# A change to a kernel

A Trainium2 kernel in Tile. Each change is traced through the code before it is run; then its result is given, and at the end why.

## The inputs

From the reference program:

~~~python
D_MODEL = 1024
BATCH = 1
SEQ = 256
DEPTH = 2
GRID_W = 64
CTX_LEN = 256
N_EVEN = (DEPTH + 1) // 2
N_ODD = DEPTH // 2
C_HYENA = D_MODEL // 2
C_NA = D_MODEL - C_HYENA
NA_HEAD_DIM = 32
NA_HEADS = C_NA // NA_HEAD_DIM
NA_WIN_R = 8
NA_WIN_C = 16
NA_QB = 16
NA_BAND = NA_QB + NA_WIN_C
HYENA_ORDER = 2
HYENA_SHORT = 3
HYENA_EMB = 33
HYENA_BANDS = (HYENA_EMB - 1) // 2
HYENA_FILTER_HID = 64
HYENA_FAST_DECAY = 0.3
HYENA_SLOW_DECAY = 1.5
HYENA_TARGET = 1e-2
F_GROUPS = 4
D_FF = 2816
N_EXPERTS = 8
TOP_K = 2
D_FF_EXPERT = 3584
N_MOD = 6
EPS = 1e-6
NEG_INF = -1e30
kernel_name = "hybrid_hyena_natten_fnet_moe_dit"
_drawn_inputs = setup_inputs
def setup_inputs(seed: int = 0) -> dict:
    key = jax.random.key(seed)
    ks = iter(jax.random.split(key, 32))
    f32 = jnp.float32
    D = D_MODEL
    def dense(shape, fan_in):
        return jax.random.normal(next(ks), shape, f32) * (fan_in ** -0.5)
    def small(shape, s):
        return jax.random.normal(next(ks), shape, f32) * s
    return {
        'x': small((BATCH, SEQ, D), 1.0),
        'c': small((BATCH, D), 1.0),
        'ctx': small((BATCH, CTX_LEN, D), 1.0),
        'c_ctx': small((D,), 1.0),
        'w_ada': dense((DEPTH, D, N_MOD * D), D),
        'b_ada': small((DEPTH, N_MOD * D), 0.02),
        'norm_g': 1.0 + small((DEPTH, 2, D), 0.02),
        'w_in': dense((N_EVEN, D, 3 * C_HYENA + 3 * C_NA), D),
        'hy_short_w': dense((N_EVEN, HYENA_SHORT, 3 * C_HYENA), HYENA_SHORT),
        'hy_short_b': small((N_EVEN, 3 * C_HYENA), 0.02),
        'hy_f_w1': dense((N_EVEN, HYENA_EMB, HYENA_FILTER_HID), HYENA_EMB),
        'hy_f_b1': small((N_EVEN, HYENA_FILTER_HID), 0.02),
        'hy_f_w2': dense((N_EVEN, HYENA_FILTER_HID, HYENA_FILTER_HID), HYENA_FILTER_HID),
        'hy_f_b2': small((N_EVEN, HYENA_FILTER_HID), 0.02),
        'hy_f_w3': dense((N_EVEN, HYENA_FILTER_HID, HYENA_ORDER * 2 * C_HYENA), HYENA_FILTER_HID),
        'hy_f_freq': 1.0 + small((N_EVEN, 2, HYENA_FILTER_HID), 0.02),
        'hy_skip': small((N_EVEN, HYENA_ORDER, C_HYENA), 0.5),
        'na_rpb': small((N_EVEN, NA_HEADS, 2 * NA_WIN_R - 1, 2 * NA_WIN_C - 1), 0.1),
        'w_mix_out': dense((N_EVEN, D, D), D),
        'ffn_w1': dense((N_EVEN, D, D_FF), D),
        'ffn_w3': dense((N_EVEN, D, D_FF), D),
        'ffn_w2': dense((N_EVEN, D_FF, D), D_FF),
        'w_fourier': dense((N_ODD, D, D), D),
        'w_router': dense((N_ODD, D, N_EXPERTS), D),
        'b_router': small((N_ODD, N_EXPERTS), 0.01),
        'moe_w1': dense((N_ODD, N_EXPERTS, D, D_FF_EXPERT), D),
        'moe_w3': dense((N_ODD, N_EXPERTS, D, D_FF_EXPERT), D),
        'moe_w2': dense((N_ODD, N_EXPERTS, D_FF_EXPERT, D), D_FF_EXPERT),
        'final_g': 1.0 + small((D,), 0.02),
    }
def setup_inputs(seed=0):
    import zlib
    import numpy as np
    out = dict(_drawn_inputs(seed))
    spreads = {}
    factors = {'hy_short_b': 3.072,
     'hy_f_b1': 3.813,
     'hy_f_b2': 5.358,
     'hy_f_freq': 3.363,
     'na_rpb': 7.129,
     'final_g': 7.531,
     'b_router': 2.876}
    for name, (base, spread) in spreads.items():
        noise = np.random.default_rng([zlib.crc32(name.encode()), seed]).standard_normal(out[name].shape)
        drawn = base * np.exp(spread * noise) if base else spread * noise
        out[name] = __import__('jax').numpy.asarray(drawn.astype(out[name].dtype))
    for name, factor in factors.items():
        out[name] = (out[name] * factor).astype(out[name].dtype)
    return out
~~~

## The kernel

This version passes the check below. Parts that the changes do not touch are left out, as marked.

~~~python
from contextlib import ExitStack
import concourse.bass as bass
import concourse.tile as tile
from concourse import mybir
from concourse._compat import with_exitstack
F32 = mybir.dt.float32
F32R = mybir.dt.float32r
I32 = mybir.dt.int32
AF = mybir.ActivationFunctionType
OP = mybir.AluOpType
AX = mybir.AxisListType
ET = mybir.EngineType
PSUM = bass.MemoryType.PSUM
P = 128
D = 1024
S = 256
ND = D // P
EPS = 1e-6
HEADS = 16
DH = 32
FF = 2816
NE = 8
# ... lines 23 to 29 stand in the diff
def backbone(ctx, tc, x, c, cx, c_ctx, w_ada, b_ada, norm_g, w_in, short_w, short_b,
             f_w1, f_b1, f_w2, f_b2, f_w3, f_freq, skip, rpb, w_mix, ffn1, ffn3, ffn2,
             w_four, w_router, b_router, moe1, moe3, moe2, final_g,
             k_ident, k_jrev, k_feats, k_dft, k_idft, k_decay, k_mask, k_four, k_tri,
             out, dbg=None, stop=None):
    nc = tc.nc
    uid = [0]
    def T(pool, shape, tag, dt=F32, bufs=None):
        uid[0] += 1
        kw = {} if bufs is None else {"bufs": bufs}
        return pool.tile(shape, dt, name=f"{tag}_{uid[0]}", tag=tag, **kw)
    def mkpool(name, bufs=1, side=None, space=None, es=None, reuse="tile"):
# ... lines 42 to 44 left out
        if space is not None:
# ... lines 46 to 48 left out
    ringA = mkpool("ringA", bufs=4)
    ring = [ringA] * 4
    def load(shape, src, eng=None, into=None):
# ... lines 52 to 54 left out
        if into is None:
            pool = ring.pop(0)
            ring.append(pool)
# ... lines 58 to 87 left out
    def mm3(ps, lh, ll, rh, rl, first, last):
        nc.tensor.matmul(ps, lh, rh, start=first, stop=False)
        nc.tensor.matmul(ps, lh, rl, start=False, stop=False)
        last_mm[0] = nc.tensor.matmul(ps, ll, rh, start=False, stop=last).ins
    def split(pool, src, shape, tag, bufs=None, eng=None):
# ... lines 93 to 97 left out
    def ada_first(ps_pool, tps_pool, tag, ttag, pool, between, spare):
        both = T(pool, [P, D], "adacc", bufs=1)
        bt, rows = both[:, 0:512], both[:, 512:D]
# ... lines 101 to 105 left out
        ps = T(ps_pool, [P, 512], tag)
# ... lines 107 to 112 left out
        nc.vector.tensor_add(rows, ps, bt)
        tp = T(tps_pool, [P, 4, P], ttag)
        for b in range(4):
            nc.tensor.transpose(tp[:, b, :], rows[:, b * P:(b + 1) * P], ident)
# ... lines 117 to 120 left out
    def ada_start(l, i, pool, bufs):
        own = row_gate(l, i) and (l, i) != (0, 2) or (l, i) == (1, 5)
        acc = T(fsp if l else wsp, [P, D], "gate5" if l and i == 5 else "gate", bufs=1) if own else T(pool, [P, D], "adacc", bufs=bufs)
        nc.gpsimd.memset(acc, 0.0)
        nc.gpsimd.dma_start(acc[0:1, :], b_ada[l:l + 1, i * D:(i + 1) * D])
        return dict(l=l, i=i, k=0, acc=acc, pool=pool)
    def ada_step(st):
        l, i, k, acc = st["l"], st["i"], st["k"], st["acc"]
        w = load([P, 2, D], w_ada[l, k * P:(k + 2) * P, i * D:(i + 1) * D].rearrange("(k p) f -> p k f", p=P))
        for kk in range(2):
            nc.vector.scalar_tensor_tensor(acc, w[:, kk, :], colA_s[:, k + kk:k + kk + 1], acc, op0=OP.mult, op1=OP.add)
        st["k"] += 2
        return st["k"] == ND
    def ada_sum(st, ps_pool, tag):
        l, i, acc = st["l"], st["i"], st["acc"]
        if not row_gate(l, i):
            ps = T(ps_pool, [P, 512], tag)
            for b in range(ND):
                nc.tensor.matmul(ps[:, b:b + 1], acc[:, b * P:(b + 1) * P], ones[:, 0:1], start=True, stop=True)
            nc.vector.tensor_copy(par(l, i), ps[:, 0:ND])
        else:
            gt = T(wsp, [P, D], "gate", bufs=1) if (l, i) == (0, 2) else acc
            for h in range(2):
                ps = T(ps_pool, [P, 512], tag)
                nc.tensor.matmul(ps, ones, acc[:, h * 512:(h + 1) * 512], start=True, stop=True)
                nc.scalar.copy(gt[:, h * 512:(h + 1) * 512], ps)
            gates[l, i] = gt
    class AdaQueue:
        def __init__(self, todo, pool, ps_pool, tag, after=None, lag=0, bufs=2):
            self.bufs = bufs
            self.todo, self.pool, self.ps, self.tag, self.after = list(todo), pool, ps_pool, tag, after
            self.cur, self.lag, self.wait = None, lag, []
# ... lines 153 to 158 left out
        def step(self):
            self.wait = [(n - 1, st) for n, st in self.wait]
            self.finish(0)
            if self.cur is None:
                if not self.todo:
                    return
                self.cur = ada_start(*self.todo.pop(0), self.pool, self.bufs)
            if ada_step(self.cur):
                self.wait.append((self.lag, self.cur))
                self.cur = None
                self.finish(0)
        def drain(self):
            while self.cur or self.todo:
                self.step()
            self.finish(self.lag)
    def affine(sc, g, name):
        a = T(glob, [P, ND], name)
        nc.vector.scalar_tensor_tensor(a, sc, 1.0, g, op0=OP.add, op1=OP.mult)
        return a
    def normalise(pool, src, tag, bufs=None, out=None, junk=None, rs=None):
        ss = T(pool, [P, 2], tag + "ss")
        rs = T(pool, [P, 2], tag + "rs") if rs is None else rs
        xn = T(pool, [P, 2, D], tag + "xn", bufs=bufs) if out is None else out
        for t in range(2):
            c1 = slice(t, t + 1)
            nc.scalar.activation(xn[:, t, :] if junk is None else junk, src[:, t, :], AF.Square, accum_out=ss[:, c1])
# ... lines 185 to 188 left out
    def hT_split(pool, xn, a, b, hi, lo, off, ps_pool, tag, keep=None, each=None, sub=None):
        for k2 in range(4):
# ... lines 191 to 195 left out
            hf = keep[:, 2 * k2:2 * k2 + 2, :] if keep is not None else T(pool, [P, 2, 2 * P], "hf", bufs=2)
            k = 2 * k2
            nc.scalar.activation(hf[:, 0, :], ps[:, 0, :], AF.Identity, bias=b[:, k:k + 1], scale=a[:, k:k + 1])
            nc.vector.tensor_scalar(hf[:, 1, :], ps[:, 1, :], a[:, k + 1:k + 2], b[:, k + 1:k + 2],
                                    op0=OP.mult, op1=OP.add)
            if hi is not None:
# ... lines 202 to 204 left out
            if each is not None:
                each(k2)
    def dump(name, ap):
        if dbg is not None and name in dbg:
# ... lines 209 to 266 left out
    def early_loads(k):
        if k == 0:
            nc.sync.dma_start(x_sb, x[0].rearrange("(t p) d -> p t d", p=P))
        if k == 2:
            ctx_box.append(load([P, 2, D], cx[0].rearrange("(t p) d -> p t d", p=P)))
# ... lines 272 to 283 left out
    def sin_layer(ps, i, name):
        arg = T(fp, [HID, S], "arg")
        nc.vector.tensor_scalar(arg, ps, colB[:, 2 + i:3 + i], colB[:, i:i + 1], op0=OP.add, op1=OP.mult)
        n = T(fp, [HID, S], "rnd")
        nc.vector.tensor_scalar(n, arg, 0.15915494309189535, MAGIC, op0=OP.mult, op1=OP.add)
        nc.vector.tensor_scalar(n, n, -MAGIC, None, op0=OP.add)
        for cc in TWO_PI:
            nc.vector.scalar_tensor_tensor(arg, n, -cc, arg, op0=OP.mult, op1=OP.add)
# ... lines 292 to 302 left out
    def spectrum(src, i, dst, tmp):
        ps = [T(psB, [P, 512], "b") for _ in range(2)]
# ... lines 305 to 307 left out
    ps = T(psB, [P, 512], "b")
    nc.tensor.matmul(ps[0:HID, 0:S], fw1, feats, start=True, stop=True)
    h1 = sin_layer(ps[0:HID, 0:S], 0, "fh1")
    ps = T(psB, [P, 512], "b")
    nc.tensor.matmul(ps[0:HID, 0:S], fw2, h1, start=True, stop=True)
    h2 = sin_layer(ps[0:HID, 0:S], 1, "fh2")
    def filters(o):
# ... lines 315 to 322 left out
        ab = [T(fp, [P, 2, 512], "ab", bufs=2) for _ in range(2)]
        for t in range(2):
            nc.scalar.activation(ab[t], hr[:, t], AF.Abs)
        nc.gpsimd.tensor_add(ab[0], ab[0], ab[1])
        nc.gpsimd.tensor_add(absum[:, o, :], ab[0][:, 0, :], ab[0][:, 1, :])
        hp = T(fp, [P, 2, 512], "ab", bufs=2)
# ... lines 329 to 338 left out
    sp = mkpool("spare", es=es_sp)
    spare = {k: T(sp, [P, 2048], f"s{k}") for k in (5, 6)}
# ... lines 341 to 360 left out
        ps = T(psA, [P, 512], "a")
# ... lines 362 to 371 left out
        ps = proj(w, m >= 4)
# ... lines 373 to 406 left out
    nc.vector.tensor_scalar(rn2, psn, EPS, None, op0=OP.add)
# ... lines 408 to 424 left out
    def conv_steps(o):
# ... lines 426 to 437 left out
        def times(i):
            A, B, C, E = (box[n] for n in "ABCE")
# ... lines 440 to 453 left out
        def inv(m):
            E, B = box["E"], box["B"]
# ... lines 456 to 594 left out
    def out_proj(src_h, src_l, wsrc, psY):
        acc = [[T(psY, [P, 512], f"y{t}{h}") for h in range(2)] for t in range(2)]
# ... lines 597 to 632 left out
    def two(pool, shape, tag, bufs=None):
        return T(pool, shape, tag + "h", F32R, bufs), T(pool, shape, tag + "l", F32R, bufs)
    def stay(n, ps):
        for _ in range(n):
# ... lines 637 to 656 left out
        ps = T(ps_pool, [P, 512], tag)
        for j in range(n):
            nc.tensor.matmul(ps[32 * j:32 * j + 32, :], ones[:, 0:32], sts[j // 2]["acc"][:, (j % 2) * 512:(j % 2 + 1) * 512],
                             start=True, stop=True, tile_position=(0, 32 * j))
        return sts, ps
    def sum_copy(sts, ps, pool):
        n = 2 * len(sts)
        rows = T(pool, [P, 512], "rows", bufs=2)
# ... lines 665 to 681 left out
    with ExitStack() as es:
# ... lines 683 to 694 left out
        def ada_begin():
            if todo:
                begun.append(ada_start(*todo.pop(0), pp, 2))
        def ada_load():
# ... lines 699 to 703 left out
            for kk in range(2):
                stts.append((w[:, kk, :], k + kk, st))
# ... lines 706 to 710 left out
        def ada_mul(n=1):
            for _ in range(n):
                if stts:
                    w, k, st = stts.pop(0)
                    nc.vector.scalar_tensor_tensor(st["acc"], w, colA_s[:, k:k + 1], st["acc"], op0=OP.mult, op1=OP.add)
                    if k == ND - 1:
                        sums.append((st, step[0]))
        step = [0]
        flips = []
        def ada_sums(lag=2):
            step[0] += 1
# ... lines 722 to 726 left out
            st, at = sums[0]
            if row_gate(st["l"], st["i"]):
                if step[0] > at + 1:
                    ada_sum(sums.pop(0)[0], psT, "t")
                return
            if len(sums) >= 2 and step[0] > sums[1][1] + lag:
                flips.append(sum_copy(*sum_rows([sums.pop(0)[0] for _ in range(2)], psT, "t"), pp))
# ... lines 734 to 741 left out
        def split2(n, eng):
            pool, tag = (wsp, "ws") if n < NU2 - 2 else (pp, "w")
            wsplits[n, 2] = [v.rearrange("p a b -> p (a b)") for v in
                             split(pool, w2tiles[n // 2][:, n % 2, :].rearrange("p (a b) -> p a b", b=P), [P, ND, P], tag,
                                   bufs=None if pool is wsp else 4, eng=eng)]
        def up(n, j, ps):
# ... lines 748 to 755 left out
        def down(n, ts=(0, 1), hs=(0, 1)):
            ah, al = asplits[n]
            wh, wl = wsplits[n, 2]
            for t in ts:
                for h in hs:
                    mm3(acc[t][h], ah[:, t * P:(t + 1) * P], al[:, t * P:(t + 1) * P],
# ... lines 762 to 769 left out
        with ExitStack() as es2:
# ... lines 771 to 797 left out
            acc = [[T(psY, [P, 512], f"y{t}{h}") for h in range(2)] for t in range(2)]
            b2 = par(0, 3)
            flat = [acc[t][h] for t in range(2) for h in range(2)]
# ... lines 801 to 804 left out
            hf = [T(np_, [P, S], "hf", bufs=ND) for _ in range(ND)]
            for n, k in enumerate(KORD + (None, None)):
                if k is not None:
                    if k % 4 < 2:
                        nc.scalar.activation(hf[k], place(k), AF.Identity, bias=b2[:, k:k + 1], scale=a2[:, k:k + 1])
                    else:
                        nc.vector.tensor_scalar(hf[k], place(k), a2[:, k:k + 1], b2[:, k:k + 1], op0=OP.mult, op1=OP.add)
# ... lines 812 to 821 left out
        for n in range(NU2):
            i, fc = divmod(n, 2)
            if fc == 0:
                for _ in range(3 if i in (0, 1, 7, 8, 9, 10) else 2):
                    ada_load()
                if i == 6:
                    nc.gpsimd.dma_start(tri, k_tri)
                    nc.gpsimd.dma_start(wr, w_router[0].rearrange("(k p) e -> p k e", p=P))
                    nc.gpsimd.dma_start(br, bass.AP(tensor=b_router.tensor, offset=b_router.offset, ap=[[0, P], [1, NE]]))
# ... lines 831 to 844 left out
            else:
                up(n, 0, both[0])
# ... lines 847 to 856 left out
            if n:
                up(n, 1, both[1])
# ... lines 859 to 866 left out
            pend.append(n)
            if len(pend) > max(1, n - NU2 + 1 + LAG):
                down(pend.pop(0))
        def ring_two():
            w = ring.pop(0)
            ring.append(w)
            w = T(w, [P, 2048], "w", F32R)
            return w[:, 0:D], w[:, D:2 * D]
        xparts = [ring_two() for _ in range(2)]
        ws = {k: ring_two() for k in KORD[:2]}
        wfour = {}
        for G in range(2):
            rows = w_four[0][4 * G * P:4 * (G + 1) * P, :].rearrange("(k m p) f -> m p k f", m=2, p=P)
            for m in range(2):
                w = load([P, 2, D], rows[m])
# ... lines 882 to 887 left out
        half = four[:, :, P + 1:P + 1 + S]
        ss, rs = T(fsp, [P, 4], "ss"), T(fsp, [P, 2], "rs")
        junk = T(pp, [P, D], "adacc", bufs=2)
        def gate_mul(t, h):
            y = T(pp, [P, 512], "rows", bufs=2)
            nc.vector.tensor_mul(y, acc[t][h], gates[0, 5][:, h * 512:(h + 1) * 512])
# ... lines 894 to 902 left out
        def g_copy(t):
            nc.scalar.mul(grams[t][0], half[:, t, :], rs[:, t:t + 1])
        def g_rest(t):
            nc.vector.scalar_tensor_tensor(grams[t][1], half[:, t, :], rs[:, t:t + 1], grams[t][0].bitcast(F32),
# ... lines 907 to 954 left out
    acc = [[T(psY, [P, 512], f"y{t}{h}") for h in range(2)] for t in range(2)]
    with ExitStack() as es:
        pp = mkpool("four", es=es)
        parts4 = lambda: two(pp, [P, 4, S], "pq", bufs=3)
        pq = [parts4() for _ in range(2)]
# ... lines 960 to 964 left out
        ys = []
# ... lines 966 to 975 left out
        f4 = [T(psF, [P, 512], "f") for _ in range(4)]
        ps1 = [*f4[:2], *acc[0], acc[1][0], *f4[2:], acc[1][1]]
# ... lines 978 to 981 left out
        def stage2(G, m):
# ... lines 983 to 997 left out
            if m == 0:
                ys.append(parts4())
            return *(v[:, m:4:2, :] for v in ys[G]), y
# ... lines 1001 to 1004 left out
        def outs(k, ts=(0, 1), hs=(0, 1)):
            wh, wl = ws[k]
            yh, yl = ys[k // 4]
            for t in ts:
                for h in hs:
                    rows, cols = slice(t * P, (t + 1) * P), slice(h * 512, (h + 1) * 512)
                    mm3(acc[t][h], yh[:, k % 4, rows], yl[:, k % 4, rows], wh[:, cols], wl[:, cols], k == KORD[0], k == KORD[-1])
# ... lines 1012 to 1016 left out
        for k in range(0, ND, 2):
            for kk in range(2):
                stage1(k + kk, 1)
            box.append(evac1(k))
# ... lines 1021 to 1023 left out
        for G in range(2):
            for m in range(2):
                box.append(stage2(G, m))
# ... lines 1027 to 1030 left out
        nc.vector.reduce_sum(wb, wr.rearrange("p k e -> p e k"), axis=AX.X)
# ... lines 1032 to 1042 left out
        lts = [acc[0][t][:, 0:P] for t in range(2)]
        for h in range(2):
            add_rows(0, h, acc[0][h])
# ... lines 1046 to 1051 left out
        def flip_rows(t, kh):
            tps[t, kh] = tp = T(psF, [P, 4, P], "f")
            for k in range(4):
                nc.tensor.transpose(tp[:, k, :], x_sb[:, t, (4 * kh + k) * P:(4 * kh + k + 1) * P], ident)
        outs(KORD[-2], (1,), (0,))
        for kh in range(2):
            flip_rows(0, kh)
# ... lines 1059 to 1061 left out
        add_rows(1, 0, acc[1][0])
        flip_rows(1, 0)
        rms_part(1, 0, ss3, junk)
        add_rows(1, 1, acc[1][1])
        rms_part(1, 1, ss3, junk)
        late = sum_rows([sums.pop(0)[0]], psF, "f")
# ... lines 1068 to 1071 left out
    mp = mkpool("moe")
    iota = T(mp, [P, S], "iota")
    nc.gpsimd.iota(iota, pattern=[[1, S]], base=0, channel_multiplier=0, allow_small_or_imprecise_dtypes=True)
    table = T(mp, [P, 6, NE], "table")
    sorted_ = T(mp, [P, 6, NE], "sorted")
    rank, gate = table[:, 0:2, :], table[:, 2:4, :]
    cnt = T(mp, [1, 3, NE], "cnt", I32)
# ... lines 1079 to 1085 stand in the diff
                                    op0=OP.is_equal, op1=OP.mult)
    def gather(pick, n, hg, bk, khs=(0, 1)):
        for kh in khs:
            ps = bk[kh % len(bk)][:, 0:4 * n].rearrange("p (a b) -> p a b", b=n)
            for k in range(4):
                for t in range(2):
                    nc.tensor.matmul(ps[:, k, :], x_sb[:, t, (4 * kh + k) * P:(4 * kh + k + 1) * P], pick[:, t, 0:n],
                                     start=(t == 0), stop=(t == 1))
            for k in range(4):
                kk = 4 * kh + k
                scale, bias = a4[:, kk:kk + 1], par(1, 3)[:, kk:kk + 1]
                if kh == 0:
                    nc.scalar.activation(hg[:, kk, 0:n], ps[:, k, :], AF.Identity, bias=bias, scale=scale)
                else:
                    nc.vector.tensor_scalar(hg[:, kk, 0:n], ps[:, k, :], scale, bias, op0=OP.mult, op1=OP.add)
    with ExitStack() as es:
# ... lines 1102 to 1104 left out
        def row_parts(t, kh, copy):
            copy(xT[:, t, kh], tps[t, kh])
        def logits(t):
            for kh in range(2):
                for k in range(4):
                    nc.tensor.matmul(lts[t][32 * k:32 * k + NE, :], wa[:, 4 * kh + k, :], xT[:, t, kh, k, :],
                                     start=(kh == 0), stop=(kh == 1), tile_position=(0, 32 * k))
        def logit_rows(t):
# ... lines 1113 to 1116 left out
            nc.vector.scalar_tensor_tensor(lg[:, t, :], ps, rs3[:, t:t + 1], br, op0=OP.mult, op1=OP.add)
# ... lines 1118 to 1120 left out
        late = sum_copy(*late, rp)
# ... lines 1122 to 1127 left out
        sum_cols(*late, psF, "f")
        logit_rows(1)
        stay(6, acc[1][1])
# ... lines 1131 to 1137 left out
        before = tri[:, P + 3 * NE:].rearrange("p (a b) -> p a b", b=NE)
        nc.vector.tensor_tensor(more, more, before.unsqueeze(1).to_broadcast(sq), op=OP.is_gt)
        place = T(rp, [P, 2, NE], "place2")
        nc.vector.reduce_sum(place.rearrange("p a b -> p (a b)"), more.rearrange("p a b c -> p (a b) c"), axis=AX.X)
        sl = T(rp, [P, 2, NE], "sl")
        nc.vector.tensor_scalar(sl, place, 2.0, None, op0=OP.is_lt)
        ps = T(psF, [P, 512], "f")[:, 0:2 * NE]
        nc.tensor.matmul(ps, tri[:, 0:P], sl.rearrange("p a b -> p (a b)"), start=True, stop=False)
        nc.tensor.matmul(ps[:, NE:2 * NE], ones, sl[:, 0, :], start=False, stop=True)
        nc.vector.scalar_tensor_tensor(rank, ps.rearrange("p (a b) -> p a b", b=NE), 1000.0, sl,
                                       op0=OP.add, op1=OP.mult)
        ps = T(psF, [P, 512], "f")[:, 0:NE]
        nc.tensor.matmul(ps, ones, sl[:, 0, :], start=True, stop=False)
        nc.tensor.matmul(ps, ones, sl[:, 1, :], start=False, stop=True)
        stay(2, acc[1][1])
# ... lines 1153 to 1164 stand in the diff
        dv = T(rp, [P, 2, NE], "dv")
        nc.vector.tensor_sub(dv, m2, m1)
        nc.vector.tensor_mul(dv, dv, lg)
        e2 = T(rp, [P, 2, 1], "e2")
        nc.vector.reduce_sum(e2.rearrange("p a b -> p (a b)"), dv, axis=AX.X)
# ... lines 1170 to 1172 left out
        nc.vector.tensor_scalar(g1, e2, 1.0, None, op0=OP.add)
# ... lines 1174 to 1181 left out
        key = T(rp, [P, NE], "key")
        nc.vector.scalar_tensor_tensor(key, table[:, 4, :], float(NE), tri[:, P:P + NE], op0=OP.mult, op1=OP.add)
        sq = [P, NE, NE]
        more = T(rp, sq, "more")
        nc.vector.tensor_tensor(more, key.unsqueeze(1).to_broadcast(sq), key.unsqueeze(2).to_broadcast(sq), op=OP.is_gt)
        place = T(rp, [P, NE], "place")
        nc.vector.reduce_sum(place, more, axis=AX.X)
        nc.vector.tensor_tensor(more, place.unsqueeze(1).to_broadcast(sq),
                                tri[:, P + NE:P + 2 * NE].unsqueeze(2).to_broadcast(sq), op=OP.is_equal)
        sq = [P, 6, NE, NE]
        each = T(rp, sq, "each")
# ... lines 1193 to 1228 stand in the diff
                if most(E_.e) > 64 * u + 32:
                    with tc.If(counts[E_.e] > 64 * u + 32) as arm:
                        fn(E_, u, False)
                    with arm.Else():
# ... lines 1233 to 1249 stand in the diff
        ws = (w1, w3) if b3 else (w3, w1)
        for k in range(ND):
            if half:
                for j in range(4):
                    w = ws[j // 2][k // 4][:, k % 4, (j % 2) * 256:(j % 2) * 256 + 256]
                    ins = nc.tensor.matmul(ps[32 * j:32 * j + 32, 0:256], hg[:, k, 0:32], w,
                                           start=(k == 0), stop=(k == ND - 1), tile_position=(0, 32 * j)).ins
            else:
                for j in range(2):
                    ins = nc.tensor.matmul(ps[64 * j:64 * j + 64, :], hg[:, k, 0:64], ws[j][k // 4][:, k % 4, :],
                                           start=(k == 0), stop=(k == ND - 1), tile_position=(0, 64 * j)).ins
            for fn in at.get(k, ()):
                if manual[0]:
                    fn()
                else:
                    with tc.issue_after(ins):
                        fn()
        nc.scalar.activation(a[b3:b3 + 64, 0:n], ps[b1:b1 + 64, 0:n], AF.Silu)
        nc.vector.tensor_mul(a[b3:b3 + 64, 0:n], a[b3:b3 + 64, 0:n], ps[b3:b3 + 64, 0:n])
    def flip(a, b3, half, dst):
        nb = 2 if half else 4
        tp = fbank[:, 0:256].rearrange("p (a b) -> p a b", b=64)
        for b in range(nb):
            nc.tensor.transpose(tp[:, b, :], a[b3:b3 + 64, b * P:(b + 1) * P], ident[b3:b3 + 64, b3:b3 + 64])
        nc.vector.tensor_copy(dst[:, 0:nb, :], tp[:, 0:nb, :])
    def down_proj(y, aT, u, half, i, w2):
        for f in range(2 if half else 4):
            if half:
                for j in range(4):
                    q, h = j % 2, side(u, j // 2)
                    fc = 2 * q + f
                    nc.tensor.matmul(y[32 * j:32 * j + 32, :], aT[:, f, 32 * q:32 * q + 32],
                                     w2[fc // 2][:, fc % 2, h * 512:(h + 1) * 512],
                                     start=(i == 0 and f == 0), stop=(i == NS - 1 and f == 1),
                                     tile_position=(0, 32 * j))
            else:
                for j in range(2):
                    h = side(u, j)
                    nc.tensor.matmul(y[64 * j:64 * j + 64, :], aT[:, f, :],
                                     w2[f // 2][:, f % 2, h * 512:(h + 1) * 512],
                                     start=(i == 0 and f == 0), stop=(i == NS - 1 and f == 3),
                                     tile_position=(0, 64 * j))
    def collect(y, u, half, dsts, gt):
        for j in range(2):
            h = side(u, j)
            b0 = 64 * j
            dst = dsts[h]
            if gt is not None:
                nc.vector.tensor_mul(dst[b0:b0 + 64, :], y[b0:b0 + 64, :], gt[b0:b0 + 64, h, :])
            else:
                nc.vector.tensor_copy(dst[b0:b0 + 64, :], y[b0:b0 + 64, :])
            if half:
                nc.vector.tensor_add(dst[b0:b0 + 32, :], dst[b0:b0 + 32, :], dst[b0 + 32:b0 + 64, :])
    def weights(E_, u, dst, ps):
        parts = ((0, 0, P), (P, 0, 64)) if u == 0 else ((0, 64 * u, 64), (64, 64 * u, 64))
        n = 2 if u == 0 else 1
        for t in range(2):
            for o, s0, w in parts:
                nc.vector.tensor_scalar(hot[:, o:o + w], iota[:, s0:s0 + w], sorted_[:, t, E_.e:E_.e + 1],
                                        sorted_[:, 2 + t, E_.e:E_.e + 1], op0=OP.is_equal, op1=OP.mult)
            for h in range(n):
                nc.tensor.transpose(ps[:, h * S + t * P:h * S + (t + 1) * P], hot[:, 64 * h:64 * h + P], ident)
        nc.scalar.copy(dst[:, 0:n, :], ps[:, 0:n * S].rearrange("p (a b) -> p a b", b=S))
    def scatter(u, src, y, bk, ts=(0, 1)):
        for t in ts:
            for h in range(2):
                po = bk[(2 * t + h) % len(bk)]
                if u == 0:
                    nc.tensor.matmul(po, src[:, h, t * P:(t + 1) * P], y[:, h, :], start=True, stop=True)
                else:
                    r = slice(64 * h, 64 * h + 64)
                    nc.tensor.matmul(po, src[r, 0, t * P:(t + 1) * P], y[r, :], start=True, stop=True)
# ... lines 1322 to 1328 stand in the diff
                 for h in range(2)] for m in (moe1, moe3)]
# ... lines 1330 to 1448 stand in the diff
        ss = T(fp, [P, 2], "ss")
        for t in range(2):
            c1 = slice(t, t + 1)
            nc.scalar.activation(x_sb[:, t, :], total[:, t, :], AF.Square, accum_out=ss[:, c1])
            nc.scalar.activation(ss[:, c1], ss[:, c1], AF.Sqrt, bias=eps_t, scale=1.0 / D)
# ... lines 1454 to 1456 left out
def constants():
    import numpy as np
    f64 = np.float64
    ident = np.eye(P, dtype=np.float32)
    jrev = np.zeros((P, P), np.float32)
# ... lines 1462 to 1464 left out
    t = np.linspace(0.0, 1.0, S, dtype=np.float32)[:, None]
    bands = np.linspace(1e-4, 15, 16, dtype=np.float32)
    ang = (np.float32(2.0 * np.pi / S) * np.arange(S, dtype=np.float32)[:, None] * bands[None, :]).astype(np.float32)
    feats = np.concatenate([t, np.cos(ang), -np.sin(ang)], axis=-1).astype(np.float32)
    par = np.stack([np.arange(0, S, 2), np.arange(1, S, 2)])
    om = 2 * np.pi * (np.arange(P, dtype=f64) + 0.5) / (2 * S)
    arg = par[:, :, None] * om
    dft = np.stack([np.cos(arg), np.sin(arg)], axis=2).transpose(1, 0, 2, 3)
    idft = np.stack([np.cos(arg), np.sin(arg)], axis=2).transpose(3, 0, 2, 1) / S
    fl = lambda a: np.ascontiguousarray(a.astype(np.float32))
    pk = lambda a: np.ascontiguousarray(a.reshape(2, P, *a.shape[1:]).swapaxes(0, 1).astype(np.float32))
    deltas = np.abs(np.linspace(np.log(1e-2) / 1.5, np.log(1e-2) / 0.3, 512, dtype=np.float32))
    decay = np.exp(-t * deltas[None, :]).astype(np.float32)
    mask = np.zeros((P, 2, 32), np.float32)
    for qc in range(2):
        for p in range(P):
            jb = 2 * qc + p // 64
            q = 16 * jb + 15 - p % 16
            ck = min(max(16 * jb - 8, 0), 32) + np.arange(32)
            cs = min(max(q - 8, 0), 48)
            mask[p, qc] = np.where((ck >= cs) & (ck < cs + 16), 0.0, -1e30)
    kn = np.arange(S)
    a = 2 * np.pi * ((kn[:, None] * kn[None, :]) % S) / S
    four = np.concatenate([np.sin(a[:, P:]), np.sin(a[:, :P]), np.cos(a)], axis=1)
# ... lines 1489 to 1495 stand in the diff
        'hy_f_b1', 'hy_f_w2', 'hy_f_b2', 'hy_f_w3', 'hy_f_freq', 'hy_skip', 'na_rpb', 'w_mix_out', 'ffn_w1',
        'ffn_w3', 'ffn_w2', 'w_fourier', 'w_router', 'b_router', 'moe_w1', 'moe_w3', 'moe_w2', 'final_g']
def kernel(**inputs):
    import numpy as np
    import concourse.bacc as bacc
# ... lines 1501 to 1503 left out
    for name, a in [(n, inputs[n]) for n in _INS] + list(constants().items()):
        a = np.ascontiguousarray(a)
        arrays[f"in_{name}_dram"] = a
        args.append(nc.dram_tensor(f"in_{name}_dram", a.shape, mybir.dt.from_np(a.dtype), kind="ExternalInput").ap())
    args.append(nc.dram_tensor("out_0_dram", (1, S, D), F32, kind="ExternalOutput").ap())
# ... lines 1509 to 1512 left out
~~~

## The check

Each version is built for the chip and then run in the instruction-level simulator with its race detector on. The run must end, and the outputs must be finite and agree with the reference within bounds. A version can fail by a data race, a semaphore race, a deadlock, NaN or inf, wrong values, a read of memory that it has not written, or a refusal by the build. The simulator fills memory that was never written with NaN and refuses most reads of bytes that still belong to an earlier tile. Tile gives a tile its slot at its first write; tiles of one tag take their slots in the order in which the code first writes them, while other ready work may be reordered; a deadlock over slots is found when the kernel is built.

## Change 1, to the kernel above

~~~diff
--- before.py
+++ after.py
@@ -23,7 +23,7 @@
 FE = 3584
 HID = 64
 EMB = 33
-ORDER = (0, 6, 1, 7, 3, 2, 5, 4)
+ORDER = (0, 1, 2, 7, 4, 5, 3, 6)
 MAGIC = 12582912.0
 TWO_PI = (6.28125, 0.0019350051879882812, 3.01992e-07)
 @with_exitstack
@@ -1079,7 +1079,7 @@
     total = T(mp, [P, 2, D], "total")
     nc.gpsimd.memset(total, 0.0)
     spread = T(mp, [P, 2, S], "spread")
-    hg0 = [T(mp, [P, ND, P], f"hg0{b}") for b in range(2)]
+    hgs = [[T(mp, [P, ND, P], f"hg{k}{b}") for b in range(2)] for k in "ab"]
     def one_hot(dst, e, src, s0, n, slots=iota):
         for t in range(2):
             nc.vector.tensor_scalar(dst[:, t, 0:n], slots[:, s0:s0 + n], src[:, t, e:e + 1], rs3[:, t:t + 1],
@@ -1153,12 +1153,14 @@
         iota1k = T(rp, [P, S], "iota1k")
         nc.gpsimd.iota(iota1k, pattern=[[1, S]], base=1000, channel_multiplier=0, allow_small_or_imprecise_dtypes=True)
         one_hot(spread, 0, rank, 0, P, iota1k)
-        nc.vector.tensor_copy(cnt[:, 2, 1:2], ps[0:1, 0:1])
-        gather(spread, P, hg0[0], [acc[1][0], acc[1][1]])
+        nc.vector.tensor_copy(cnt[:, 2, 1:3], ps[0:1, 0:2])
+        gather(spread, P, hgs[0][0], [acc[1][0], acc[1][1]])
         EN = [ET.PE, ET.Activation, ET.DVE]
-        _, counts = nc.values_load_multi_w_load_instructions(cnt[0:1, 2, 1:2], engines=EN, min_val=0, max_val=S)
+        _, counts = nc.values_load_multi_w_load_instructions(cnt[0:1, 2, 1:3], engines=EN, min_val=0, max_val=S)
         nc.vector.tensor_scalar(rank, rank, -1000.0, None, op0=OP.add)
         one_hot(spread[:, :, P:], 0, rank, P, 64)
+        second = hgs[1][1].rearrange("p (t a) b -> p t (a b)", t=2)
+        one_hot(second, 1, rank, 0, P)
         m1, m2 = T(rp, [P, 2, NE], "m1"), T(rp, [P, 2, NE], "m2")
         nc.vector.tensor_scalar(m1, place, 0.0, None, op0=OP.is_equal)
         nc.vector.tensor_sub(m2, sl, m1)
@@ -1193,36 +1195,41 @@
         nc.vector.tensor_tensor(each, table.unsqueeze(2).to_broadcast(sq), more.unsqueeze(1).to_broadcast(sq), op=OP.mult)
         nc.vector.reduce_sum(sorted_.rearrange("p a b -> p (a b)"), each.rearrange("p a b c -> p (a b) c"), axis=AX.X)
         nc.vector.tensor_copy(cnt[:, 0:2, :], sorted_[0:1, 4:6, :])
-        nc.vector.reduce_max(key[0:1, 0:1], sorted_[0:1, 4, :], axis=AX.X)
+        nc.vector.tensor_copy(key[0:1, :], sorted_[0:1, 4, :])
+        nc.vector.tensor_scalar(key[0:1, 1:2], key[0:1, 1:2], 64.0, None, op0=OP.add)
+        nc.vector.reduce_max(key[0:1, 0:1], key[0:1, :], axis=AX.X)
         nc.vector.tensor_copy(cnt[:, 2, 0:1], key[0:1, 0:1])
         dump("rank", rank)
         dump("gate", gate)
     es_pf.close()
     NS = FE // 512
-    NU = 3
     up = mkpool("unit")
     manual = [True]
     psW = mkpool("psW", bufs=1, space=PSUM)
     psYM = mkpool("psYM", bufs=1, space=PSUM)
+    UNITS = (3, 2)
     hg1 = T(up, [P, ND, 64], "hg1")
-    acts = [T(up, [P, 512], f"a{n}") for n in range(2)]
-    actT = [[T(up, [P, 4, 64], f"aT{u}_{j}") for j in range(NS)] for u in range(NU)]
-    ysb0 = T(up, [P, 2, 512], "ysb0")
-    ysb1 = T(up, [P, 512], "ysb1")
-    ys_ps = [T(psYM, [P, 512], f"y{u}") for u in range(NU + 1)]
-    banks = [T(psW, [P, 512], f"w{b}") for b in range(4)]
-    fbank = banks[3]
+    acts = [T(up, [P, 512], f"a{n}") for n in range(3)]
+    actT = [[T(up, [P, 4, 64], f"aT{k}{u}") for u in range(UNITS[k])] for k in range(2)]
+    ysb = [T(up, [P, 2, 512], f"ysb{k}") for k in range(2)]
+    ysb1 = T(up, [P, 512], "ythird")
+    ys_ps = [[T(psYM, [P, 512], f"y{k}{u}") for u in range(UNITS[k])] for k in range(2)]
+    banks = [T(psW, [P, 512], f"w{b}") for b in range(3)]
+    fbank = banks[2]
     hot = T(up, [P, P + 64], "hot")
-    LATE = 64 * NU
     side = lambda u, j: j ^ (u & 1)
-    most = lambda e: S if e == 0 else min(S, 2 * S // ORDER[e])
+    most = lambda e: S if e < 2 else min(S, 2 * S // (ORDER[e] - 1))
     class Expert:
         def __init__(self, e):
-            self.e = e
+            self.e, self.k = e, e % 2
+            self.hg = hgs[self.k][e // 2 % 2]
+            self.aT, self.ys, self.ysb = actT[self.k], ys_ps[self.k], ysb[self.k]
         def rows(self, u):
-            return hg1 if u == 2 else hg0[self.e % 2][:, :, 64 * u:64 * u + 64]
+            return hg1 if u == 2 else self.hg[:, :, 64 * u:64 * u + 64]
+        def act(self, u):
+            return acts[2] if self.k else acts[(u + 1) // 2]
         def low(self, u, i):
-            return 64 * ((self.e * NS + i) % 2 if u == 0 else u % 2)
+            return 64 * ((self.e // 2 * NS + i) % 2 if u == 0 and not self.k else u % 2)
     def extra_units(E_, fn):
         def level(u):
             with tc.If(counts[E_.e] > 64 * u):
@@ -1233,17 +1240,17 @@
                         fn(E_, u, True)
                 else:
                     fn(E_, u, True)
-                if u < NU - 1 and most(E_.e) > 64 * (u + 1):
+                if u < UNITS[E_.k] - 1 and most(E_.e) > 64 * (u + 1):
                     level(u + 1)
         level(1)
     def base_unit(E_, fn):
         if E_.e == 0:
-            fn(False)
+            fn(E_, 0, False)
             return
         with tc.If(counts[E_.e] > 32) as arm:
-            fn(False)
+            fn(E_, 0, False)
         with arm.Else():
-            fn(True)
+            fn(E_, 0, True)
     def up_proj(ps, hg, a, b3, half, w1, w3, at):
         n = 256 if half else 512
         b1 = 64 - b3
@@ -1322,7 +1329,7 @@
                 xs = total[:, t, h * 512:(h + 1) * 512]
                 nc.vector.tensor_add(xs, xs, po)
     def which(m, e):
-        return m[0, 0] if e == 0 else m[0, bass.ds(idx[e], 1)].rearrange("o k f -> (o k) f")
+        return m[0, e] if e < 2 else m[0, bass.ds(idx[e], 1)].rearrange("o k f -> (o k) f")
     def load_up(e, i):
         fs = slice(i * 512, (i + 1) * 512)
         return [[load([P, 4, 512], which(m, e)[h * 512:(h + 1) * 512, fs].rearrange("(k p) f -> p k f", p=P))
@@ -1330,119 +1337,128 @@
     def load_down(e, i):
         return [load([P, 2, D], which(moe2, e)[i * 512 + h * 256:i * 512 + (h + 1) * 256, :]
                      .rearrange("(k p) f -> p k f", p=P)) for h in range(2)]
-    cur = Expert(0)
-    past = old = gt = None
+    def do_up(E_, u, half, i, w, work=()):
+        at = {3: [lambda: flip(E_.act(u), E_.low(u, i - 1), half, E_.aT[u])]} if i else {}
+        for k, fn in work:
+            at.setdefault(k, []).append(fn)
+        up_proj(banks[u % 2], E_.rows(u), E_.act(u), E_.low(u, i), half, *w, at)
+    def do_down(E_, u, half, i, w2, gt=None):
+        if i == NS - 1:
+            flip(E_.act(u), E_.low(u, i), half, E_.aT[u])
+        down_proj(E_.ys[u], E_.aT[u], u, half, i, w2)
+        if i == NS - 1:
+            collect(E_.ys[u], u, half, (ysb1, ysb1) if u == 2 else (E_.ysb[:, 0, :], E_.ysb[:, 1, :]), gt)
+    def last_down(E_, w2, gt=None):
+        fn = lambda E_, u, half: do_down(E_, u, half, NS - 1, w2, gt)
+        base_unit(E_, fn)
+        extra_units(E_, fn)
     idx = []
-    for e in range(NE + 1):
-        nxt = None
-        if e == 1:
-            nc.gpsimd.memset(ysb0, 0.0)
+    NP = NE // 2
+    cur, old, gt = (Expert(0), Expert(1)), None, None
+    wide = lambda t: t.rearrange("p (h a) b -> p h (a b)", h=2)
+    tail_spread = wide(hgs[1][NP % 2])[:, :, 0:S]
+    for p in range(NP):
+        A, B = cur
+        nxt = (Expert(2 * p + 2), Expert(2 * p + 3)) if p < NP - 1 else None
+        if p == 0:
+            nc.gpsimd.memset(ysb[0], 0.0)
+            nc.gpsimd.memset(ysb[1], 0.0)
+        if p == 1:
             _, vals = nc.values_load_multi_w_load_instructions(cnt[0:1, 1, :], engines=[ET.SP], min_val=0, max_val=NE - 1)
             idx.extend(vals)
         for i in range(NS):
-            if e == 0 and i == 2:
-                _, vals = nc.values_load_multi_w_load_instructions(cnt[0:1, 0, 1:], engines=EN, min_val=0, max_val=S)
+            if p == 0 and i == 2:
+                _, vals = nc.values_load_multi_w_load_instructions(cnt[0:1, 0, 2:], engines=EN, min_val=0, max_val=S)
                 counts = [*counts, *vals]
             first, last = i == 0, i == NS - 1
-            pi = i - 1
-            def do_flip(E_, u, half, j):
-                flip(acts[(u + 1) // 2], E_.low(u, j), half, actT[u][j])
-            def do_up(E_, u, half, work=()):
-                at = {} if first else {3: [lambda: do_flip(E_, u, half, pi)]}
-                for k, fn in work:
-                    at.setdefault(k, []).append(fn)
-                ps = banks[1 + u % 2] if u else (banks[0], ys_ps[3])[i % 2]
-                up_proj(ps, E_.rows(u), acts[(u + 1) // 2], E_.low(u, i), half, w1, w3, at)
-            def do_down(E_, u, half):
-                if first:
-                    do_flip(E_, u, half, NS - 1)
-                down_proj(ys_ps[u], actT[u][i], u, half, i, w2)
-                if last:
-                    collect(ys_ps[u], u, half, (ysb1, ysb1) if u == 2 else (ysb0[:, 0, :], ysb0[:, 1, :]), gt if e == NE else None)
             work = []
-            if past is not None and i in (1, 2):
-                if i == 1:
-                    work.append((2, lambda: weights(past, 0, spread, banks[1])))
-                work.append((7, lambda: scatter(0, spread, ysb0, [banks[1], fbank], (i - 1,))))
-            if e < NE - 1 and i == 3:
-                nxt = Expert(e + 1)
-                one_hot(spread, nxt.e, sorted_, 0, 192)
-                work += [(5 + 2 * kh, lambda kh=kh: gather(spread, P, hg0[nxt.e % 2], [fbank, banks[1]], (kh,)))
-                         for kh in range(2)]
-            if e == NE - 1 and i == 3:
-                diag = hg0[NE % 2]
-                gt = diag.rearrange("p (h a) b -> p h (a b)", h=2)
+            if p == 0 and first:
+                work += [(2 + 3 * kh, lambda kh=kh: gather(second, P, B.hg, [fbank, banks[1]], (kh,))) for kh in range(2)]
+            if old and 1 <= i <= 4:
+                E_, t = old[(i - 1) // 2], (i - 1) % 2
+                if t == 0:
+                    work.append((2, lambda: weights(E_, 0, spread, banks[1])))
+                work.append((7, lambda: scatter(0, spread, E_.ysb, [banks[1], fbank], (t,))))
+            if nxt and i >= 5:
+                E_ = nxt[6 - i]
+                one_hot(spread, E_.e, sorted_, 0, P if E_.k else P + 64)
+                work += [(5 + 2 * kh, lambda kh=kh: gather(spread, P, E_.hg, [fbank, banks[1]], (kh,))) for kh in range(2)]
+            if not nxt and i == 5:
+                diag = hgs[0][NP % 2]
+                gt = wide(diag)
                 nc.vector.tensor_tensor(diag, ident.unsqueeze(1).to_broadcast([P, ND, P]),
                                         par(1, 5).unsqueeze(2).to_broadcast([P, ND, P]), op=OP.mult)
                 def gate_rows(h, bk):
                     nc.tensor.matmul(bk, ones, gt[:, h, :], start=True, stop=True)
                     nc.scalar.copy(gt[:, h, :], bk)
                 work += [(5, lambda: gate_rows(0, fbank)), (7, lambda: gate_rows(1, banks[1]))]
-            if e < NE:
-                w1, w3 = load_up(e, i)
-                base_unit(cur, lambda half: do_up(cur, 0, half, work))
-            else:
-                for k, fn in work:
-                    fn()
-            if e > 0:
-                w2 = load_down(e - 1, i)
-            if e == 0 and first:
+            if not nxt and last:
+                work += [(4, lambda: weights(A, 0, spread, banks[1])), (6, lambda: weights(B, 0, tail_spread, banks[1]))]
+            def step(E_, u, half, w, w2, work=()):
+                do_up(E_, u, half, i, w, work)
+                if i:
+                    do_down(E_, u, half, i - 1, w2)
+            w = load_up(A.e, i)
+            w2 = load_down(A.e, i - 1) if i else load_down(old[0].e, NS - 1) if old else None
+            base_unit(A, lambda E_, u, half: step(E_, u, half, w, w2, work))
+            if p == 0 and first:
                 with tc.If(counts[0] > P):
                     gather(spread[:, :, P:], 64, hg1, banks[1:3])
-            def all_down():
-                if e > 0:
-                    base_unit(old, lambda half: do_down(old, 0, half))
-                    extra_units(old, do_down)
-            if first:
-                all_down()
-            if e < NE:
-                extra_units(cur, do_up)
-            if e == 0 and i == 1:
+            if old and first:
+                last_down(old[0], w2)
+            extra_units(A, lambda E_, u, half: step(E_, u, half, w, w2))
+            if old and i == 2 and most(old[0].e) > P:
+                with tc.If(counts[old[0].e] > P):
+                    weights(old[0], 2, spread, banks[1])
+                    scatter(2, spread, ysb1, [fbank, banks[1]])
+            w = load_up(B.e, i)
+            w2 = load_down(B.e, i - 1) if i else load_down(old[1].e, NS - 1) if old else None
+            if old and first:
+                last_down(old[1], w2)
+            base_unit(B, lambda E_, u, half: step(E_, u, half, w, w2))
+            extra_units(B, lambda E_, u, half: step(E_, u, half, w, w2))
+            if p == 0 and i == 1:
                 es_man.close()
                 manual[0] = False
-            if not first:
-                all_down()
-            if last and nxt is not None and most(nxt.e) > P:
-                with tc.If(counts[nxt.e] > P):
+            if nxt and last and most(nxt[0].e) > P:
+                with tc.If(counts[nxt[0].e] > P):
                     gather(spread[:, :, P:], 64, hg1, banks[1:3])
-            if past is not None and i == 2 and most(past.e) > P:
-                with tc.If(counts[past.e] > P):
-                    weights(past, 2, spread, banks[1])
-                    scatter(2, spread, ysb1, [fbank, banks[1]])
-            if e == NE and i == 3:
+            if not nxt and i == 5:
                 for t in range(2):
                     for h in range(2):
                         xs = total[:, t, h * 512:(h + 1) * 512]
                         nc.vector.tensor_mul(xs, xs, gt[:, h, :])
                         nc.vector.tensor_add(xs, xs, x_sb[:, t, h * 512:(h + 1) * 512])
-                weights(old, 0, spread, banks[1])
-        past, old, cur = old, cur, nxt
-    _, big = nc.values_load_multi_w_load_instructions(cnt[0:1, 2, 0:1], engines=EN + [ET.SP], min_val=0, max_val=S)
-    with tc.If(big[0] > LATE):
+        old, cur = cur, nxt
+    for E_ in old:
+        last_down(E_, load_down(E_.e, NS - 1), gt)
+    _, big = nc.values_load_multi_w_load_instructions(cnt[0:1, 2, 0:1], engines=EN + [ET.SP], min_val=0, max_val=S + 64)
+    with tc.If(big[0] > 64 * UNITS[0]):
         _, late = nc.values_load_multi_w_load_instructions(cnt[0:1, 0, :], engines=EN + [ET.SP], min_val=0, max_val=S)
         for e in range(NE):
-            if most(e) <= LATE:
-                continue
-            with tc.If(late[e] > LATE):
-                E_ = Expert(e)
-                sp = hg1.rearrange("p (t a) b -> p t (a b)", t=2)
-                hg = hg0[1 - NE % 2]
-                one_hot(sp, e, sorted_, LATE, 64)
-                gather(sp, 64, hg, banks[1:3])
-                for i in range(NS):
-                    w1, w3 = load_up(e, i)
-                    w2 = load_down(e, i)
-                    up_proj(banks[0], hg, acts[0], 64, False, w1, w3, {})
-                    flip(acts[0], 64, False, actT[0][i])
-                    down_proj(ys_ps[3], actT[0][i], 0, False, i, w2)
-                collect(ys_ps[3], 0, False, (acts[1], acts[1]), gt)
-                weights(E_, NU, sp, banks[1])
-                scatter(NU, sp, acts[1], [fbank, banks[1]])
-    scatter(0, spread, ysb0, [banks[b] for b in (0, 2, 3, 1)])
-    if most(past.e) > P:
-        with tc.If(counts[past.e] > P):
-            weights(past, 2, spread, banks[1])
-            scatter(2, spread, ysb1, [banks[b] for b in (0, 2, 3, 1)])
+            for s0 in range(64 * UNITS[e % 2], min(S, most(e)), 64):
+                with tc.If(late[e] > s0):
+                    E_ = Expert(e)
+                    sp = hg1.rearrange("p (t a) b -> p t (a b)", t=2)
+                    hg = hgs[0][1 - NP % 2]
+                    one_hot(sp, e, sorted_, s0, 64)
+                    gather(sp, 64, hg, banks[1:3])
+                    for i in range(NS):
+                        w1, w3 = load_up(e, i)
+                        w2 = load_down(e, i)
+                        up_proj(banks[0], hg, acts[0], 64, False, w1, w3, {})
+                        flip(acts[0], 64, False, actT[0][0])
+                        down_proj(ys_ps[0][0], actT[0][0], 0, False, i, w2)
+                    collect(ys_ps[0][0], 0, False, (acts[1], acts[1]), gt)
+                    weights(E_, s0 // 64, sp, banks[1])
+                    scatter(s0 // 64, sp, acts[1], [fbank, banks[1]])
+    free = [*banks, *ys_ps[0], *ys_ps[1]]
+    scatter(0, spread, old[0].ysb, free[:4])
+    scatter(0, tail_spread, old[1].ysb, free[4:])
+    if most(old[0].e) > P:
+        with tc.If(counts[old[0].e] > P):
+            weights(old[0], 2, spread, banks[1])
+            scatter(2, spread, ysb1, free[2:6])
     with ExitStack() as es:
         fp = mkpool("fin", es=es)
         fg = load([P, D], bass.AP(tensor=final_g.tensor, offset=final_g.offset, ap=[[0, P], [1, D]]))
@@ -1489,7 +1505,7 @@
     tri = (np.arange(P)[:, None] < np.arange(P)[None, :]).astype(np.float32)
     pick = ((np.arange(P)[:, None] - np.arange(NE)[None, :]) % 32 == 0).astype(np.float32)
     order = np.tile(np.where(np.arange(NE)[None, :] < np.arange(NE)[:, None], -1.2e-38, 0.0).astype(np.float32).ravel(), (P, 1))
-    extra = np.tile(np.float32([1e6, -1, -2, -3, -4, -5, -6, -7, *ORDER]), (P, 1))
+    extra = np.tile(np.float32([2e6, 1e6, -2, -3, -4, -5, -6, -7, *ORDER]), (P, 1))
     return dict(k_ident=ident, k_jrev=jrev, k_feats=fl(feats[par.ravel()].T), k_dft=fl(dft), k_idft=fl(idft),
                 k_decay=pk(decay[par.ravel()]), k_mask=mask, k_four=pk(four), k_tri=np.concatenate([tri, extra, pick, order], axis=1))
 _INS = ['x', 'c', 'ctx', 'c_ctx', 'w_ada', 'b_ada', 'norm_g', 'w_in', 'hy_short_w', 'hy_short_b', 'hy_f_w1',
~~~

### Trace

**Step 1, the hunks in order.**
- `ORDER` becomes (0,1,2,7,4,5,3,6). `extra` becomes 2e6, 1e6, -2 and so on.
- `hg0` (2 tiles) becomes `hgs` (4 tiles) in pool `moe`.
- `cnt[:, 2, 1:3]` is loaded as two registers. A one-hot `second` is built inside `hgs[1][1]`.
- `key` takes the counts, with slot 1 raised by 64, then an in-place maximum.
- Pool `unit`: three `acts`, five `actT`, two `ysb`, tag `ythird`. PSUM: five `ys_ps`, three `banks`, `fbank` = `banks[2]`.
- `Expert` gains `k`, `hg`, `act` and a new `low`; `most` and `UNITS` change.
- The loop goes over 4 pairs with 7 slices each. Down-projection lags by one slice and uses one `aT` per unit.
- The late pass and the final scatters are rewritten.

**Step 2, sorting and bounds.** The key is `count*8 + extra`. Slot 0 has at least 2e6, slot 1 about 1e6 to 1.002e6, the others at most 2046. Hence `place` is 0 and 1 for experts 0 and 1, which matches `ORDER[0:2]`, and static `m[0, e]` for e < 2 names the right weights. All keys are integers below 2^24, hence exact, and -2..-7 break ties. The (r-1)th largest of the remaining counts is at most 512//(r-1), as `most` says: slots 2..7 give 256, 85, 170, 128, 256, 102. Odd slots other than 1 stay within 128, so `UNITS` = 2 covers them.

**Step 3, the late test.** Does `big > 192` catch every overflow? Slot 1 carries +64, so it exceeds 192 exactly when its count exceeds 128. Even slots exceed it above 192. The largest value is 320 = `S + 64`. The ranges are e=0: [192]; e=1: [128,192]; e=2 and e=6: [192]; the rest are empty. The maximum writes `key[0:1, 0:1]`, which is also an input element, but a reduction yields its single result after reading the row, so no later input is disturbed.

**Step 4, registers.** `counts` has two entries until p=0, i=2, then six from `cnt[0:1, 0, 2:]`, eight in all. Trips i=0 and 1 use only `counts[0]` and `counts[1]`. `idx` is filled at p=1 before `load_up(2, 0)`. The loads before it use e 0 and 1 only.

**Step 5, `second`.** `hgs[1][1]`, [P,8,128], viewed as [P,2,512]; columns 0:128 are written by `one_hot(second, 1, rank, 0, P)` after -1000 was added, so unselected rows are -1000 and match no slot. `gather(second, P, B.hg, ...)` reads exactly 0:128 and writes `hgs[1][0]`. The next writer of `hgs[1][1]` is expert 3's gather at i=5. No unwritten byte is read.

**Step 6, PSUM.** 3 + 5 = 8 banks, the same as the old 4 + 4. Do groups collide? A's base unit accumulates in `banks[0]`; work uses `banks[1]` and `fbank`; the flip at k=3 uses `fbank`. Unit 1 uses `banks[1]`, unit 2 uses `banks[0]` after the base unit has been evacuated. The Trainium skill's page on PSUM says that a second `first_mm` in one bank and quadrant clears an open group's bits. Here the only groups left open across slices are in `ys_ps`, each with its own bank. A half unit puts four starts in four separate quadrants.

That page also warns of different row tiles writing one bank. Flips with b3 = 0 and 64 share `fbank`, but each ends in `tensor_copy` from it, so the next flip depends on that copy, and the copy on the earlier transposes. Scatters end in a `tensor_add` likewise.

**Step 7, act and aT lifetimes.** For A, p=0: low(0,i) = 64*(i%2), so i=6 leaves rows 0:64. At p=1, i=0, (7+0)%2 = 1, so the new A writes rows 64:128 before `last_down(old[0], w2)` flips rows 0:64. p=1, i=6 gives 13%2 = 1 and p=2, i=0 gives 14%2 = 0; the alternation holds. Extra units use `acts[1]`, rows 64 for u=1 and 0 for u=2, and the new A's extras come after `last_down`. B always uses the same rows of `acts[2]`, and there `last_down(old[1], w2)` stands before `base_unit(B, ...)`. With one `aT`, slice i's step flips i-1 into it and `do_down(i-1)` reads it; the next flip is a tracked overwrite.

**Step 8, accumulation limits.** For i=1..6 `do_down` runs slices 0..5; slice 6 runs in `last_down`, with start at slice 0 and stop at 6. In `do_down`, `collect` runs only there. All 128 rows of y are written in both the half and the full form.

**Step 9, `spread` and `ysb`, middle trip p=1.** i=0 collects the old pair. i=1 computes weights for old A and scatters t=0; i=2 scatters t=1, then the third unit; i=3 and 4 serve old B. i=5 builds expert 5's one-hot, gathered at k=5 and 7; i=6 expert 4's with 192 columns, whose last 64 feed `hg1` after all units of that slice. Each overwrite follows its readers. Do the lambdas bind late to a changed `E_` or `t`? They run inside `base_unit` of the same slice, before any reassignment. Rows of `ysb` not written by unit 1 are zero from `memset` or finite, and meet zero weights.

**Step 10, last pair.** `gt` lies in `hgs[0][0]`; A (e=6) uses `hgs[0][1]`, B (e=7) `hgs[1][1]`, so `tail_spread` in `hgs[1][0]` is free. `total` is scaled at i=5, after the old pair's scatters at 1..4. The pair's own output gets `gt` in `collect`. The late pass reuses `hgs[0][1]`, `hg1`, `acts` and `ys_ps[0][0]`, all finished, and leaves `spread`, `tail_spread`, `ysb` and `ysb1` alone. The last scatters use `free[:4]` and `free[4:]`, four banks each.

**Step 11, engines in branches.** `counts` lives on PE, ACT and DVE; code in those arms is matmul, activation, copy and vector work only. Loads stand outside, or in the late block whose engines include SP.

**Step 12, ring and space.** One step holds 4 + 2 loads alive, the old maximum also, and releases them before B's six; `last_down` consumes the two at i=0. No cycle appears. `moe` grows by 8 KiB per partition; `unit` goes from 33.75 to 23.75 KiB. The total during routing, when `unit` is not yet open, rests on omitted lines and cannot be formed.

**Step 13, weighing.** No fault was found on any printed path. The riskiest new access is A's new activation written before the old A's last flip; `64 * ((self.e // 2 * NS + i) % 2 ...)` closes it. The 8 KiB in `moe` while the router's pools are open remains a small build risk. A pass is forecast.

Verdict before the run: it passes the check (chance of passing: 83 in 100).

### Result

The version passed the check. It also gave the right result on a Trainium2 chip.

## Why change 1 passed

A near version deadlocked:

~~~text
DeadlockException: Deadlock detected!
Tile ysb1_947_5449 (needed by I-8243, BassTileConditionalBlock from kernel.py::1235) is waiting for a slot of tag 'ysb1' of pool 'unit' (bufs=1); all of that tag's slots are held by ysb1_946_5448.
Tile w_1055_8849 (needed by I-8850, InstDMACopy from kernel.py::65) is waiting for a slot of tag 'w' of pool 'ringA' (bufs=4); all of that tag's slots are held by w_1037_8163, w_1038_8165, w_1053_8586, w_1054_8588.
If the tiles on a line above must be live at the same time, raise bufs= for their tag or give some of them another tag.
  line 1525, in kernel: with tile.TileContext(nc) as tc:
~~~

From that version to this one:

~~~diff
--- before.py
+++ after.py
@@ -1213,5 +1213,5 @@
     actT = [[T(up, [P, 4, 64], f"aT{k}{u}") for u in range(UNITS[k])] for k in range(2)]
     ysb = [T(up, [P, 2, 512], f"ysb{k}") for k in range(2)]
-    ysb1 = T(up, [P, 512], "ysb1")
+    ysb1 = T(up, [P, 512], "ythird")
     ys_ps = [[T(psYM, [P, 512], f"y{k}{u}") for u in range(UNITS[k])] for k in range(2)]
     banks = [T(psW, [P, 512], f"w{b}") for b in range(3)]
~~~

The easiest break is a tag collision in pool `unit`. `ysb = [T(up, [P, 2, 512], f"ysb{k}") for k in range(2)]` makes the tags `ysb0` and `ysb1`. The older kernel had one `ysb0` and one separate tile tagged `ysb1`, so its names were distinct. Here the third-unit tile gets its own tag: `ysb1 = T(up, [P, 512], "ythird")`.

The near version kept `"ysb1"` there. Rule (code and message): tiles of one tag share its `bufs` slots, here one. `ysb[1]`, likely `ysb1_946_5448`, takes the slot at `nc.gpsimd.memset(ysb[1], 0.0)` in p = 0. It is still read in `scatter(0, tail_spread, old[1].ysb, free[4:])` after the loop. The third tile, likely `ysb1_947_5449`, is first written by `collect` in a conditional block of `last_down(old[0], w2)` at p = 1. It needs a slot that cannot be released until code behind it has run, so the build stops. The message's `ringA` line is likely the knock-on: loads wait for weights whose readers sit behind that block.

With `ythird` each tile has its own slot. The banks (3 + 5 = 8) and activation halves also hold, as the trace shows. The simulator and chip runs passed.

The trace in hindsight. The forecast was right. The recounts agree: `most` gives 256, 85, 170, 128, 256, 102 for slots 2 to 7; `unit` is 33.75 then 23.75 KiB; `moe` grows 8 KiB; banks are 3 + 5.

Steps 7 to 10 decided it, on lifetimes. Yet the tag names were never compared: step 1 lists "tag `ythird`" and no step asks whether `f"ysb{k}"` could meet it. Step 12's "No cycle appears" covers only the ring and rests on left-out `load` lines. Its doubt about `moe` space during routing is settled by the build.

To carry over. When one tile becomes a list with tags from an f-string, expand every tag and compare it with the other tags of that pool; two tiles live together under one tag with bufs=1 deadlock the build.
